# A change to a kernel

A Trainium2 kernel in raw Bass. Each change is traced through the code before it is run; then its result is given, and at the end why.

## The inputs

From the reference program:

~~~python
D_MODEL = 1024
BATCH = 1
SEQ = 256
DEPTH = 2
HEAD_DIM = 64
N_SB_HEADS = 12
SB_WIDTH = N_SB_HEADS * HEAD_DIM
N_MEM_HEADS = 4
MEM_WIDTH = N_MEM_HEADS * HEAD_DIM
MEM_TOKENS = 256
MIX_WIDTH = SB_WIDTH + MEM_WIDTH
POOL_WINDOWS = (2, 4, 8, 16)
N_POOL_GROUPS = len(POOL_WINDOWS)
POOL_WIDTH = SB_WIDTH
POOL_GROUP = POOL_WIDTH // N_POOL_GROUPS
D_FF = -(-8 * D_MODEL // (3 * 256)) * 256
SB_BLOCK = 128
N_A_LAYERS = DEPTH // 2
N_B_LAYERS = DEPTH - N_A_LAYERS
EPS = 1e-6
DEPTH_2 = 1
N_HEADS_A = 8
N_IDX_HEADS = 8
IDX_DIM = 32
TOPK_TOKENS = 256
N_HEADS_B = 8
N_KV_GROUPS_B = 2
HEADS_PER_GROUP = N_HEADS_B // N_KV_GROUPS_B
CMP_BLOCK = 32
CMP_STRIDE = 16
CMP_HIDDEN = 128
SLC_BLOCK = 64
N_SLC_BLOCKS = 16
WINDOW = 512
FORCED_SCORE = 1.0e4
N_BUCKETS = 32
MAX_DISTANCE = 128
D_FF_2 = 4 * D_MODEL
Q_BLOCK_A = 128
Q_BLOCK_B = 64
W_QA = N_HEADS_A * HEAD_DIM
W_KA = HEAD_DIM
W_VA = HEAD_DIM
W_QI = N_IDX_HEADS * IDX_DIM
W_KI = IDX_DIM
W_WI = N_IDX_HEADS
def setup_inputs(seed=0):
    out = dict(first_inputs(seed))
    for name, value in second_inputs(seed + 1).items():
        if name != "x":
            out[name + "_2"] = value
    return out
def setup_inputs(seed=0):
    import zlib
    import numpy as np
    out = dict(_drawn_inputs(seed))
    spreads = {}
    factors = {'mem_norm': 8.0,
     'kv_norm': 2.841,
     'b_norm_mix': 4.897,
     'norm_mix_2': 3.283,
     'cmp_pe_k_2': 8.0,
     'cmp_pe_v_2': 3.078,
     'norm_mlp_2': 3.141,
     'norm_final_2': 2.727}
    for name, (base, spread) in spreads.items():
        noise = np.random.default_rng([zlib.crc32(name.encode()), seed]).standard_normal(out[name].shape)
        drawn = base * np.exp(spread * noise) if base else spread * noise
        out[name] = __import__('jax').numpy.asarray(drawn.astype(out[name].dtype))
    for name, factor in factors.items():
        out[name] = (out[name] * factor).astype(out[name].dtype)
    return out
~~~

## The kernel

This version passes the check below. Parts that the changes do not touch are left out, as marked.

~~~python
from contextlib import ExitStack
import numpy as np
import concourse.bass as bass
from concourse import mybir
S = 256
D = 1024
P = 128
KC = D // P
FF1 = 2816
FF2 = 4096
SB = 768
HD = 64
# ... lines 13 to 16 left out
NEG = -1.0e30
TAKEN = -3.0e38
TABLE_J0 = 255
C_QA, C_KA, C_VA, C_QI, C_KI, C_WI, C_QB, C_KVB, C_GB = 0, 512, 576, 640, 896, 928, 936, 1448, 2216
C_KC, C_VC, C_KS, C_VS, C_KW, C_VW = (C_KVB + 128 * n for n in range(6))
# ... lines 22 to 26 left out
U0, G0, EMPTIED_BY, PAIR = {}, {}, [], []
_u = 0
for _n, _c, _g, _e in JOBS:
    U0[_n], G0[_n] = _u, len(EMPTIED_BY)
# ... lines 31 to 34 left out
def emptied(g, engine):
    return EMPTIED_BY[:g + 1].count(engine)
# ... lines 37 to 44 left out
A0 = {"mem_a": 0, "mem_b": 4, "nsa": 8, "dsa": 24}
O0 = {"mem_a": 0, "sb": 2, "mem_b": 8, "nsa": 10, "dsa": 14}
def build(nc, A):
    fp32, f32r, i32 = mybir.dt.float32, mybir.dt.float32r, mybir.dt.int32
    ACT, ALU, AX = mybir.ActivationFunctionType, mybir.AluOpType, mybir.AxisListType
    ctx = ExitStack()
    with ctx:
        def sem(name):
            return ctx.enter_context(nc.semaphore(name))
        first = (nc.sbuf_base + 31) // 32 * 32
        plan = {"at": 0}
        def place(name, cols, dt=fp32, at=None):
            if at is None:
                at = plan["at"]
                plan["at"] += cols
            return nc.alloc_sbuf_tensor_at(name, [P, cols], dt, offset=first + 4 * at)
        w_lo = place("w_lo", NRAW * UNIT, f32r)
        raw = place("raw", NRAW * UNIT, at=0)
        w_hi = place("w_hi", NRAW * UNIT, f32r)
        x_sb = place("x_sb", 2 * D)
        a_hi = place("a_hi", KC * S, f32r)
        a_lo = place("a_lo", KC * S, f32r)
# ... lines 67 to 72 stand in the diff
        h_hi = place("h_hi", 32 * S, f32r)
        h_lo = place("h_lo", 32 * S, f32r)
        r2 = plan["at"]
        xn = place("xn", 2 * D)
        kvm = place("kvm", 2 * 2 * 512)
        work_b = plan["at"]
# ... lines 79 to 85 stand in the diff
        pct = place("pct", 512)
        cw = place("cw", 706)
        gates = place("gates", 2 * 2 * D, at=r2)
        mlp_a = place("mlp_a", 2 * 1024, at=r2)
        mlp_b = place("mlp_b", 2 * 1024, at=work_b)
        gfin = place("gfin", D, at=work_b)
        assert first + 4 * plan["at"] <= nc.sbuf_usable_end, (first + 4 * plan["at"], nc.sbuf_usable_end)
        cur = {"at": r1}
        def over(name, cols):
            t = place(name, cols, at=cur["at"])
            cur["at"] += cols
            assert cur["at"] <= r2, name
            return t
# ... lines 99 to 105 left out
        stage = over("stage", 512 + 16)
# ... lines 107 to 111 left out
        qB = over("qB", 2 * D)
        qTB = over("qTB", 8 * S)
        kTB = over("kTB", 6 * S)
        mkTB = over("mkTB", 512)
        sbE = over("sbE", 2 * 384)
        sbL = over("sbL", 2 * 384)
        sbW = over("sbW", 2 * 384)
        cur["at"] = r1
# ... lines 120 to 125 stand in the diff
        s_hi, s_lo, s_mm = sem("hi_split"), sem("lo_split"), sem("unit_multiplied")
        s_gact, s_gdve = sem("groups_emptied_act"), sem("groups_emptied_dve")
        s_x, s_mem, s_cst, s_pin, s_out = (sem(n) for n in ("x_loaded", "mem_loaded", "consts_loaded",
                                                                  "pool_loaded", "out_stored"))
        s_tabp, s_tab, s_tabd, s_strip = sem("table_product"), sem("table_copied"), sem("table_stored"), sem("strips_loaded")
        s_gamT, s_gam = sem("gamma_transposed"), sem("gamma_copied")
        s_ssq, s_rst, s_half, s_sig = sem("squares_summed"), sem("rms_inverted"), sem("half_multiplied"), sem("gates_ready")
        s_tp, s_nhi, s_nlo = sem("normed_transposed"), sem("normed_hi"), sem("normed_lo")
        s_dve, s_act = sem("dve_chain"), sem("act_chain")
        s_gfin, s_tin, s_sbc = sem("final_gamma_loaded"), sem("table_inputs_loaded"), sem("sb_consts_loaded")
        s_pool, s_poolc, s_grp = sem("pooled"), sem("pooled_copied"), sem("grouped")
        s_ghi, s_glo = sem("grouped_hi"), sem("grouped_lo")
        s_qk, s_qkc = sem("qk_transposed"), sem("qk_copied")
        s_lg, s_m, s_e, s_p = sem("logits"), sem("row_max"), sem("exps"), sem("probs")
        s_pt, s_ptc, s_pv = sem("probs_transposed"), sem("probsT_copied"), sem("values_mixed")
        s_ohi, s_olo = sem("pair_hi"), sem("pair_lo")
        s_z, s_sbe, s_sbl, s_tri, s_arg, s_wt, s_sbpv = (sem(n) for n in ("sb_scores", "sb_log1p", "sb_softplus",
            "sb_summed", "sb_exponent", "sb_weights", "sb_mixed"))
        s_sg, s_hb, s_ht, s_hhi, s_hlo = (sem(n) for n in ("gate_act", "hidden", "hidden_transposed",
                                                         "hidden_hi", "hidden_lo"))
        s_x2p, s_x2h, s_x2, s_gel, s_cmpp, s_cmpc = (sem(n) for n in ("cmp_tokens", "cmp_hi", "cmp_lo",
            "cmp_gelu", "cmp_kv", "cmp_kv_copied"))
        s_uarg, s_tanh = sem("gelu_arg"), sem("gelu_tanh")
        s_clg, s_clm, s_cex, s_cp, s_cpt, s_cptc = (sem(n) for n in ("cmp_logits", "cmp_shifted", "cmp_exps",
            "cmp_probs", "cmp_probsT", "cmp_probsT_copied"))
# ... lines 151 to 156 stand in the diff
        s_peT, s_pec, s_x2t = sem("embeddings_transposed"), sem("embeddings_copied"), sem("cmp_tokens_transposed")
        def tok(t, cols, T):
            return t[:, T * cols:(T + 1) * cols]
        def ch(t, c, n=1):
# ... lines 161 to 163 left out
        def bank(b, lo=0, hi=512):
            return ps[:, b, lo:hi]
        def pair_banks(q, lo=0, hi=512):
# ... lines 167 to 173 left out
        nmax = [tiny[:, 16 + 2 * n:18 + 2 * n] for n in range(2)]
        rsum = [tiny[:, 20 + 2 * n:22 + 2 * n] for n in range(2)]
        rrec = [tiny[:, 24 + 2 * n:26 + 2 * n] for n in range(2)]
        cmx, csum, crec = (tiny[:, 32 + 16 * n:48 + 16 * n] for n in range(3))
        gb = tiny[:, 80:128]
        wi = tiny[:, 128:144]
        top8 = tiny[:, 144:160]
# ... lines 181 to 192 left out
        def _(sp):
            sp.dma_start(ident[:, :], A["ident"]).then_inc(s_cst, 16)
            sp.dma_start(gamrow[0:NGROW, :], A["gamma_rows"]).then_inc(s_cst, 16)
# ... lines 196 to 238 left out
        def _(pool):
# ... lines 240 to 248 left out
            for n, kv in enumerate(("k", "v")):
                pool.dma_start(per[16 * n:16 * n + 16, :], A[f"cmp_pe_{kv}_2"].rearrange("(j r) d -> j (r d)", r=2))\
                    .then_inc(s_ind, 16)
                pool.dma_start(w2[:, HD * n:HD * n + HD], A[f"cmp_w2_{kv}_2"]).then_inc(s_ind, 16)
            pool.wait_ge(s_mm, U0["down2"] + 1)
            pool.dma_start(gfin[:, :], A["norm_final_2"].partition_broadcast(P)).then_inc(s_gfin, 16)
        @block.scalar
        def _(act):
            A_ = nc.scalar.activation
            chain = [0]
            def link(ins):
                chain[0] += 1
                ins.then_inc(s_act, 1)
                act.wait_ge(s_act, chain[0])
            def split_hi(us, i=0, n=UNIT):
                act.wait_ge(s_raw[us % NRAW], 16 * (us // NRAW + 1) + 16 * i)
                if not (isinstance(i, int) and us + 4 * i < NRAW):
                    act.wait_ge(s_mm, 4 * i + us - NRAW + 1)
                A_(ring(w_hi, us)[:, 0:n], ring(raw, us)[:, 0:n], ACT.Copy).then_inc(s_hi, 1)
# ... lines 268 to 276 left out
            def transposed_hi(k, dsts, banks):
                for r in banks:
                    act.wait_ge(s_tp, 4 * k + r + 1)
                    for j in range(2):
                        for g, hi in dsts:
                            c = 2 * r + j
                            src = bank(4 + r, S * j, S * j + S)
                            if g is None:
                                ins = A_(ch(hi, c), src, ACT.Copy)
                            else:
                                ins = A_(ch(hi, c), src, ACT.Copy, scale=gam[:, g + c:g + c + 1])
                    ins.then_inc(s_nhi, 1)
            def enter_norm(norm, prev, set_, dsts, following):
                split_hi(U0[following])
                split_hi(U0[following] + 1)
                transposed_hi(SET[set_], dsts, (0, 1))
                act.wait_ge(s_gdve, emptied(G0[prev], "dve"))
                squares(norm, x_sb, 0)
# ... lines 295 to 313 stand in the diff
                        a = a0 + i - 1
                        act.wait_ge(s_pt, a + 1)
                        if a >= 2:
                            act.wait_ge(s_pv, a - 1)
                        wd = units[i - 1]["w"][1][1]
# ... lines 319 to 330 stand in the diff
            def presplit(name):
                for j in range(2):
                    split_hi(U0[name] + j)
# ... lines 334 to 336 left out
            def empty_group(g, view, norm, func=ACT.Copy, hi=512):
# ... lines 338 to 340 left out
                ins.then_inc(s_gact, 1)
# ... lines 342 to 359 left out
            def empty_wide(name, dst, units, norm, then):
                act.wait_ge(s_mm, U0[name] + units)
# ... lines 362 to 370 left out
            act.wait_ge(s_mm, U0["mem_a"] + 2)
            empty_group(G0["mem_a"], both(kvm[:, 0:1024], 512, 0), "mem")
            for r in range(4):
                act.wait_ge(s_pool, r + 1)
                A_(poolT[0:96, 512 * r:512 * r + 512], ps[0:96, 4 + r, :], ACT.Copy).then_inc(s_poolc, 1)
            act.wait_ge(s_mm, U0["mem_b"] + 2)
            empty_group(G0["mem_b"], both(kvm[:, 1024:2048], 512, 0), "mem")
            presplit("a_out")
            for c in range(6):
                act.wait_ge(s_grp, c + 1)
                g = 8 * len(GAMMAS) + c
                A_(ch(m_hi, c), bank(c % 4, 0, S), ACT.Copy, scale=gam[:, g:g + 1]).then_inc(s_ghi, 1)
            def q_copy(k, dst, b, scale):
                act.wait_ge(s_qk, k + 1)
                A_(dst, bank(b), ACT.Copy, scale=scale).then_inc(s_qkc, 1)
            act.wait_ge(s_tabp, 1)
# ... lines 387 to 393 stand in the diff
                def body(bs, i, last=False, final=False):
                    b_of = bs + 2 * i
                    if not last:
                        for q in range(1 if final else 2):
                            split_hi(U0[name] + 2 * bs + 2 + q, i)
                        act.wait_ge(s_mm, U0[name] + 2 * bs + 2 + 4 * i)
                        if not isinstance(b_of, int) or b_of >= 2:
                            act.wait_ge(s_gdve, emptied(G0[name] - 1, "dve") + b_of - 1)
                        for T in range(2):
                            g0 = 1024 * (bs % 2) + 256 * T
                            ins = A_(mlp_a[:, g0:g0 + 256], bank(2 * PAIR[G0[name] + bs] + T, 0, 256), ACT.Sigmoid,
                                     scale=rst[norm][:, T:T + 1])
# ... lines 406 to 408 left out
                    if last or not isinstance(b_of, int) or b_of >= 1:
                        b = bs - 1
                        act.wait_ge(s_ht, done + b + 1 + 2 * i)
                        A_(h_hi[:, bass.ds(512 * b + 1024 * i, 512)], bank(4 + b % 2), ACT.Copy).then_inc(s_hhi, 1)
# ... lines 413 to 427 left out
            for b in range(3):
# ... lines 429 to 431 left out
                act.wait_ge(s_mm, U0["kv"] + 2 * b + 2)
# ... lines 433 to 440 left out
            for i in range(NSB + 3):
                if i < NSB:
# ... lines 443 to 446 left out
                    link(A_(e, bank(L0 + i % 4, 0, 384), ACT.Abs))
                    link(A_(e, e, ACT.Exp, scale=-1.0))
                    A_(e, e, ACT.Ln, bias=1.0).then_inc(s_sbe, 1)
                if 1 <= i <= NSB:
                    act.wait_ge(s_arg, i)
                    w = sbW[:, 384 * ((i - 1) % 2):384 * ((i - 1) % 2) + 384]
# ... lines 453 to 459 stand in the diff
            gated_act("b_gu", 11, "b_ffn")
            rest("b_down", 11)
            enter_norm("final1", "b_down", "mix2", [(GCOL["norm_mix_2"], a_hi)], "front")
# ... lines 463 to 467 left out
            for b in range(5):
                us = U0["front"] + 2 * b + 2
# ... lines 470 to 477 left out
                act.wait_ge(s_mm, min(us, U0["cmp"]))
                n = 512 if b < 4 else 192
                empty_group(G0["front"] + b, both(front, W_FRONT, 512 * b, n), "front", hi=n)
            act.wait_ge(s_gact, emptied(G0["front_rest"], "act"))
            A_(gb.rearrange("p (t n) -> p t n", t=2), both(front, W_FRONT, C_GB, 24), ACT.Sigmoid).then_inc(s_gb, 1)
            act.preload_act_table(ACT.Exp)
            act.wait_ge(s_peT, 1)
            A_(peT, bank(6, 0, 32), ACT.Copy).then_inc(s_pec, 1)
            act.wait_ge(s_x2p, 1)
            A_(x2h, pb[:, 0:960], ACT.Copy).then_inc(s_x2h, 1)
# ... lines 488 to 490 left out
            def index_relu(h):
# ... lines 492 to 494 left out
                A_(pt[:, 512 * (h % 2):512 * (h % 2) + 512], bank(L0 + h % 2), ACT.Relu).then_inc(s_rl, 1)
# ... lines 496 to 498 left out
            A_(gth, ga2, ACT.Tanh).then_inc(s_tanh, 1)
# ... lines 500 to 503 left out
            A_(vcmp, bank(7, 0, 128), ACT.Copy).then_inc(s_cmpc, 1)
            for h in range(4, 8):
                index_relu(h)
            def gate_block(b):
                act.wait_ge(s_mm, U0["gates"] + 2 * b + 2)
                empty_group(G0["gates"] + b, both(gates, 2 * D, 512 * b), "front")
            act.wait_ge(s_clm, 1)
            A_(pc_v, pc_v, ACT.Exp).then_inc(s_cex, 1)
            split_hi(U0["gates"] + 2)
            act.wait_ge(s_cpt, 1)
# ... lines 514 to 526 stand in the diff
            presplit("branch_b")
            split_hi(U0["out2"])
            transposed_hi(SET["branches"], [(None, a_hi)], (0, 1))
            split_hi(U0["out2"] + 1)
# ... lines 531 to 534 left out
            def up2(bs, i, last=False, final=False):
                b_of = bs + 2 * i
                if not last:
                    for q in range(1 if final else 2):
                        split_hi(U0["up2"] + 2 * bs + 2 + q, i)
                    act.wait_ge(s_mm, U0["up2"] + 2 * bs + 2 + 4 * i)
                    if not isinstance(b_of, int) or b_of >= 2:
                        act.wait_ge(s_hb, b_of - 1)
                    for T in range(2):
                        r0 = 1024 * (bs % 2) + 512 * T
                        ins = A_(mlp_a[:, r0:r0 + 512], bank(2 * PAIR[G0["up2"] + bs] + T), ACT.Relu,
                                 scale=rst["mlp2"][:, T:T + 1])
                    ins.then_inc(s_gact, 1)
# ... lines 548 to 564 left out
            for nb in range(2):
                act.wait_ge(s_gdve, emptied(G0["down2"] + nb, "dve"))
                squares("final2", x_sb, nb)
        @block.vector
        def _(dve):
            V = nc.vector
            chain = [0]
            def link(ins):
                chain[0] += 1
                ins.then_inc(s_dve, 1)
                dve.wait_ge(s_dve, chain[0])
# ... lines 576 to 599 left out
            def transposed_lo(k, dsts, banks):
                for r in banks:
                    dve.wait_ge(s_nhi, 4 * k + r + 1)
                    for j in range(2):
                        for g, hi, lo in dsts:
                            c = 2 * r + j
                            src, h = bank(4 + r, S * j, S * j + S), ch(hi, c).bitcast(fp32)
# ... lines 607 to 612 left out
            def half_done(name, nb, units):
                if nb == 0:
                    dve.wait_ge(s_half, HALF[name] + 1)
                else:
                    dve.wait_ge(s_mm, U0[name] + units)
            def add_to_x(name, units, nb):
                half_done(name, nb, units)
                v = x_sb[:, :].rearrange("p (t n) -> p t n", t=2)[:, :, 512 * nb:512 * nb + 512]
                V.tensor_tensor(v, v, pair_banks(PAIR[G0[name] + nb]), ALU.add).then_inc(s_gdve, 1)
            def enter_norm(norm, prev, units, set_, dsts, following):
                split_lo(U0[following])
                split_lo(U0[following] + 1)
                add_to_x(prev, units, 0)
                transposed_lo(SET[set_], dsts, (0,))
                add_to_x(prev, units, 1)
                transposed_lo(SET[set_], dsts, (1, 2, 3))
                inverse_rms(norm).then_inc(s_rst, 1)
            def pair_lo(end):
                o, c = end
# ... lines 632 to 678 stand in the diff
            link(V.memset(pc[:, :], 0.0))
            dve.wait_ge(s_gam, 1)
            g1, g2 = GCOL["norm_mix_2"], GCOL["final_norm"]
            V.tensor_tensor(gam[:, g1:g1 + 8], gam[:, g1:g1 + 8], gam[:, g2:g2 + 8], ALU.mult).then_inc(s_dve, 1)
            chain[0] += 1
# ... lines 684 to 701 left out
            for c in range(6):
                dve.wait_ge(s_ghi, c + 1)
                g = 8 * len(GAMMAS) + c
                V.scalar_tensor_tensor(ch(m_lo, c), bank(c % 4, 0, S), gam[:, g:g + 1], ch(m_hi, c).bitcast(fp32),
                                       ALU.mult, ALU.subtract).then_inc(s_glo, 1)
            softmax_units("mem_a", MEM_UNITS["mem_a"])
            rest("a_out", 4)
            def gated_dve(name, done, norm):
                def body(bs, i, last=False, final=False):
                    b_of = bs + 2 * i
                    if not last:
# ... lines 713 to 717 left out
                        def times(dst, lo, sem_):
# ... lines 719 to 796 left out
            for n in range(2):
                dve.wait_ge(s_x2t, n + 1)
                for par in range(2):
                    for g in range(2):
                        src = ps[64 * par:64 * par + 64, 4 + n, S * g + par:S * g + par + 1]
                        src = bass.AP(src.tensor, src.offset, [src.ap[0], [2, 16], [16, 15]])
                        pe_ = peT[64 * par:64 * par + 64, 16 * n:16 * n + 1]
                        pe_ = bass.AP(pe_.tensor, pe_.offset, [pe_.ap[0], [1, 16], [0, 15]])
                        dst = pb[64 * par:64 * par + 64, 480 * n:480 * n + 480]\
# ... lines 806 to 820 left out
            def index_sum(h):
# ... lines 822 to 824 left out
                for T in range(2):
                    r = pt[:, 512 * (h % 2) + 256 * T:512 * (h % 2) + 256 * T + 256]
                    s_ = sc[:, 256 * T:256 * T + 256]
# ... lines 828 to 837 left out
            V.tensor_tensor(gel, gth, ga1, ALU.mult).then_inc(s_gel, 1)
# ... lines 839 to 842 left out
            for T in range(2):
                for odd in range(2):
# ... lines 845 to 848 left out
                    src = bank(4 + odd, 60 * T, 60 * T + 60).rearrange("p (h n) -> p h n", h=4)
# ... lines 850 to 858 left out
            link(V.tensor_scalar(csum, csum, 1.0e-30, None, ALU.max))
            link(V.reciprocal(crec, csum))
            dve.wait_ge(s_gb, 1)
            link(V.tensor_tensor(crec.rearrange("p (t n) -> p t n", t=2), crec.rearrange("p (t n) -> p t n", t=2),
                                 gb.rearrange("p (t n) -> p t n", t=2)[:, :, 0:8], ALU.mult))
            V.tensor_tensor(pc_v, pc_v, per_row(crec), ALU.mult).then_inc(s_cp, 1)
            split_lo(U0["gates"] + 2)
# ... lines 866 to 888 stand in the diff
            dve.wait_ge(s_sig, 1)
            for nb in range(2):
                v = gv[:, :, 512 * nb:512 * nb + 512]
                V.tensor_tensor(v, v, pair_banks(PAIR[G0["branch_a"] + nb]), ALU.mult).then_inc(s_gdve, 1)
# ... lines 893 to 895 left out
            for nb in range(2):
# ... lines 897 to 899 left out
                V.tensor_tensor(vb, vb, pair_banks(PAIR[G0["branch_b"] + nb]), ALU.mult).then_inc(s_gdve, 1)
                dve.wait_ge(s_gdve, emptied(G0["branch_b"] + nb, "dve"))
                V.tensor_tensor(va, va, vb, ALU.add).then_inc(s_mx, 1)
# ... lines 903 to 907 left out
            def up2(bs, i, last=False, final=False):
                b_of = bs + 2 * i
                if not last:
                    for q in range(1 if final else 2):
                        split_lo(U0["up2"] + 2 * bs + 2 + q, i)
                    dve.wait_ge(s_gact, emptied(G0["up2"] - 1, "act") + b_of + 1)
# ... lines 914 to 940 left out
        def _(pe):
            MM = nc.tensor.matmul
            def group_free(g):
                before = [h for h in range(g) if PAIR[h] == PAIR[g]]
                if before:
                    e = EMPTIED_BY[before[-1]]
                    pe.wait_ge(s_gact if e == "act" else s_gdve, emptied(before[-1], e))
            def mult_pieces(us, pieces, parts, first, last, before=None, need=None):
                wp = [ring(t, us) for t in (w_hi, w_lo)]
                for n, (c, b, wd, off) in enumerate(pieces):
                    if before and n in before:
                        before[n]()
                    if need:
                        need(c)
                    for pn, (ap_, wp_) in enumerate(PASSES):
                        for T in range(2):
                            ins = MM(ps[:, b + T, 0:wd], chT(parts[ap_], c, T), wp[wp_][:, off:off + wd],
                                     start=(c == first and pn == 0), stop=(c == last and pn == 2))
                return ins
            def block_unit(us, i, q, g, parts, wd=512, nk=4, before=None, need=None):
                pe.wait_ge(s_lo, us + 1 + 4 * i)
                mult_pieces(us, [(nk * q + k, 2 * PAIR[g], wd, wd * k) for k in range(nk)], parts, 0, KC - 1,
                            before, need).then_inc(s_mm, 1)
            def wide_job(name, n, parts, c0=0, before=None, need=None, tail=None, between=None):
# ... lines 965 to 985 left out
                for j in range(first_j, last_j):
                    us = U0[name] + j
# ... lines 988 to 993 left out
                    if j == n - 1 and name in HALF:
# ... lines 995 to 998 left out
                        columns(j, 1, (1,)).then_inc(s_mm, 1)
                    else:
                        mult_pieces(us, pieces, parts, *lim, before=calls, need=need)\
                            .then_inc(s_mm, 1)
                if last_j < n:
                    pe.wait_ge(s_lo, U0[name] + n - 1)
                    columns(n - 2, 0)
                    columns(n - 2, 1, (0,))
                    pe.wait_ge(s_lo, U0[name] + n)
                    columns(n - 1, 0).then_inc(s_half, 1)
                    columns(n - 2, 1, (1,)).then_inc(s_mm, 1)
# ... lines 1010 to 1012 left out
                    columns(n - 1, 1, (1,)).then_inc(s_mm, 1)
# ... lines 1014 to 1026 left out
            def flips(src, banks):
                for r in banks:
                    for j in range(2):
                        c = 2 * r + j
                        for T in range(2):
                            ins = nc.tensor.transpose(bank(4 + r, S * j + P * T, S * j + P * T + P),
                                                      src(T)[:, P * c:P * c + P], ident[:, :])
                    ins.then_inc(s_tp, 1)
            def x_flips(prev, nb):
                def call():
# ... lines 1037 to 1048 stand in the diff
                    if i + 1 < n:
                        ahead(i + 1)
                    if 1 <= i <= n:
                        a, u = a0 + i - 1, units[i - 1]
                        pe.wait_ge(s_p, a + 1)
                        if a >= 2:
                            pe.wait_ge(s_ptc, a - 1)
                        src = pb[:, 512 * (a % 2):512 * (a % 2) + 512]
                        for lo, to in u["tr"]:
                            ins = nc.tensor.transpose(bank(TB + a % 2, to, to + P), src[:, lo:lo + P], ident[:, :])
                        ins.then_inc(s_pt, 1)
                    if 2 <= i < n + 2:
                        a, u = a0 + i - 2, units[i - 2]
                        pe.wait_ge(s_ptc, a + 1)
                        if u["pair"][1] and u["pair"][0] >= 2:
# ... lines 1064 to 1071 stand in the diff
            pe.wait_ge(s_x, 16)
            flips(lambda T: tok(x_sb, D, T), range(4))
            pe.wait_ge(s_gam, 1)
            def mem_flip(r):
# ... lines 1076 to 1083 left out
            pe.wait_ge(s_gact, emptied(G0["in"] + 1, "act"))
# ... lines 1085 to 1093 left out
            pe.wait_ge(s_gact, emptied(G0["mem_b"], "act"))
# ... lines 1095 to 1118 left out
            pe.wait_ge(s_dve, 3)
            MM(ps[0:16, 6, 0:512], relb[0:33, :], onehot[0:33, :], start=True, stop=True).then_inc(s_tabp, 1)
            two_chunks(4, lambda c, T: tok(projA, D, T)[:, SB + P * c:SB + P * c + P])
            two_chunks(5, mem_keys(0))
            def mem_attention(stage, l, qT, mkT):
                def logits(h, u, b):
                    r = slice(64 * (h % 2), 64 * (h % 2) + 64)
                    for T in range(2):
                        ins = MM(bank(b, S * T, S * T + S), qT[r, S * (h // 2) + P * T:S * (h // 2) + P * T + P],
                                 mkT[r, S * (h // 2):S * (h // 2) + S], start=True, stop=True)
                    return ins
                def values(h, u, p_, o):
                    for M in range(2):
                        v0 = 1024 * l + 512 * M + 256 + HD * h
# ... lines 1133 to 1139 stand in the diff
            mem_attention("mem_a", 0, qTA, mkTA)
            pe.wait_ge(s_olo, 2)
            wide_job("a_out", 4, MH, tail=x_flips("a_out", 0))
            def gated_pe(name, done, set_, prev):
                need = normed(set_)
                def mult(bs, i):
# ... lines 1146 to 1148 left out
                    else:
                        pe.wait_ge(s_gdve, emptied(G0[name] - 1, "dve") + b_of - 1)
# ... lines 1151 to 1155 left out
                def flip(bs, i, bound=False):
                    b_of = bs + 2 * i
                    pe.wait_ge(s_gdve, emptied(G0[name] - 1, "dve") + b_of + 1)
# ... lines 1159 to 1267 left out
            for n in range(2):
                us = U0["cmp"] + n
# ... lines 1270 to 1276 left out
                ins.then_inc(s_mm, 1)
# ... lines 1278 to 1300 left out
            def q_head(slot0, h, T):
                return TT[64 * (h % 2):64 * (h % 2) + 64, S * (slot0 + h // 2) + P * T:S * (slot0 + h // 2) + P * T + P]
# ... lines 1303 to 1309 left out
            block_job("gates", 1, AH)
            pe.wait_ge(s_cp, 1)
            for hh in range(2):
                for T in range(2):
                    ins = nc.tensor.transpose(bank(7, S * hh + P * T, S * hh + P * T + P),
# ... lines 1315 to 1345 stand in the diff
                def call():
                    pe.wait_ge(s_mx, nb + 1)
                    flips(lambda T: tok(gates, 2 * D, T), (2 * nb, 2 * nb + 1))
                return call
            wide_job("branch_b", 2, MH, c0=4, tail=mix_flips(0))
            wide_job("out2", 4, AH, before={0: {2: mix_flips(1)}}, need=normed("branches"), tail=x_flips("out2", 0))
            up_need = normed("mlp2")
            def up_mult(bs, i):
# ... lines 1354 to 1356 left out
                else:
                    pe.wait_ge(s_gact, emptied(G0["up2"] - 1, "act") + b_of - 1)
# ... lines 1359 to 1386 left out
WHOLE, CAUSAL = ((0, 256), (256, 512)), ((0, 128), (128, 384))
def units_of(o0, chunk0, heads):
    out = []
    for h, branches in enumerate(heads):
        for n, b in enumerate(branches):
            end = h % 2 == 1 and n == len(branches) - 1
            out.append({"bias": None, "sel": False, "gate": None, "cmp": False, "head": h, "first": n == 0,
                        "last": n == len(branches) - 1, "pair": (o0 + h // 2, h % 2 == 0 and n == 0),
# ... lines 1395 to 1413 stand in the diff
    i = np.arange(P)
    le = (i[:, None] < i[None, :]).astype(np.float32)
    one = np.ones((P, P), np.float32)
    tri = -(i[:, None] >= i[None, :]).astype(np.float32)
    neg = np.where(le > 0, 0.0, NEG).astype(np.float32)
# ... lines 1419 to 1478 left out
~~~

## The check

Each version is built for the chip and then run in the instruction-level simulator with its race detector on. The run must end, and the outputs must be finite and agree with the reference within bounds. A version can fail by a data race, a semaphore race, a deadlock, NaN or inf, wrong values, a read of memory that it has not written, or a refusal by the build. The simulator fills memory that was never written with NaN and refuses most reads of bytes that still belong to an earlier tile.

## Change 1, to the kernel above

~~~diff
--- before.py
+++ after.py
@@ -67,6 +67,7 @@
         m_hi = place("m_hi", KC * S, f32r)
         m_lo = place("m_lo", KC * S, f32r)
         ident = place("ident", P)
+        ident_r = place("ident_r", P, f32r)
         gam = place("gam", NGROW + 2)
         tiny = place("tiny", 256)
         r1 = plan["at"]
@@ -79,7 +80,7 @@
         pb = place("pb", 2 * 512)
         pt = place("pt", 2 * 512)
         sc = place("sc", 512)
-        sel = place("sel", 512)
+        sel = place("sel", 512, f32r)
         sbc = place("sbc", 2 * P + 768, at=plan["at"] - 1024)
         caus = place("caus", 512)
         pc = place("pc", 512)
@@ -120,6 +121,7 @@
         strip = over("strip", 16 * 384)
         front = over("front", 2 * W_FRONT)
         TT = over("TT", 16 * S)
+        prob = over("prob", 3 * 384)
         ps = ctx.enter_context(nc.psum_tensor("ps", [P, 8, 512], fp32))
         L0, TB, OB = 4, 6, 2
         s_raw = [sem(f"raw_loaded{i}") for i in range(NRAW)]
@@ -151,6 +153,8 @@
         s_gb, s_ix, s_rl, s_ac = (sem(n) for n in ("head_gates", "index_products", "index_relu",
                                                        "index_summed"))
         s_mx = sem("branches_mixed")
+        s_sel = sem("selection_ready")
+        s_idr = sem("identity_rounded")
         s_fin = sem("final_rows")
         s_ind = sem("cmp_inputs_loaded")
         s_gm = sem("gated_product")
@@ -295,19 +299,18 @@
                 transposed_hi(SET[set_], dsts, (2, 3))
                 act.wait_ge(s_gdve, emptied(G0[prev] + 1, "dve"))
                 squares(norm, x_sb, 1)
-            def softmax_units(stage, units, psum_logits, beside=None):
+            def softmax_units(stage, units):
                 a0, n = A0[stage], len(units)
                 for i in range(n + 3):
                     if i < n:
                         a = a0 + i
                         act.wait_ge(s_m, a + 1)
                         w = units[i]["w"]
-                        if psum_logits and a >= 2:
+                        if a >= 2:
                             act.wait_ge(s_pt, a - 1)
                         for T in range(2):
-                            dst = pb[:, 512 * (a % 2) + w[T][0]:512 * (a % 2) + w[T][1]]
-                            src = bank(L0 + a % 2, *w[T]) if psum_logits else dst
-                            ins = A_(dst, src, ACT.Exp, bias=nmax[a % 2][:, T:T + 1],
+                            ins = A_(pb[:, 512 * (a % 2) + w[T][0]:512 * (a % 2) + w[T][1]],
+                                     bank(L0 + a % 2, *w[T]), ACT.Exp, bias=nmax[a % 2][:, T:T + 1],
                                      accum_out=rsum[a % 2][:, T:T + 1])
                         ins.then_inc(s_e, 1)
                     if 1 <= i <= n:
@@ -319,12 +322,12 @@
                         A_(pt[:, 512 * (a % 2):512 * (a % 2) + wd], bank(TB + a % 2, 0, wd), ACT.Copy).then_inc(s_ptc, 1)
                     if i >= 3 and units[i - 3]["end"] is not None:
                         pair_hi(units[i - 3]["end"], s_pv, a0 + i - 2)
-                    if beside:
-                        beside(i)
             def pair_hi(end, sem_, val):
                 o, c = end
                 act.wait_ge(sem_, val)
                 A_(ch(m_hi, c), bank(OB + o % 2, 0, S), ACT.Copy).then_inc(s_ohi, 1)
+            act.wait_ge(s_cst, 32)
+            A_(ident_r[:, :], ident[:, :], ACT.Copy).then_inc(s_idr, 1)
             act.wait_ge(s_gamT, 1)
             A_(gam[:, 0:NGROW], bank(0, 0, NGROW), ACT.Copy).then_inc(s_gam, 1)
             act.wait_ge(s_gam, 1)
@@ -387,7 +390,7 @@
             A_(stage[0:16, 0:512], ps[0:16, 6, 0:512], ACT.Copy).then_inc(s_tab, 1)
             q_copy(0, qTA[:, :], 4, HD ** -0.5)
             q_copy(1, mkTA[:, :], 5, 1.0)
-            softmax_units("mem_a", MEM_UNITS["mem_a"], True)
+            softmax_units("mem_a", MEM_UNITS["mem_a"])
             rest("a_out", 4)
             def gated_act(name, done, norm):
                 act.wait_ge(s_rst, NORM[norm] + 1)
@@ -453,7 +456,7 @@
                     A_(w, w, ACT.Exp).then_inc(s_wt, 1)
                 if i >= 3 and (i - 3) % 2:
                     pair_hi((O0["sb"] + (i - 3) // 2, (i - 3) // 2), s_sbpv, i - 2)
-            softmax_units("mem_b", MEM_UNITS["mem_b"], True)
+            softmax_units("mem_b", MEM_UNITS["mem_b"])
             rest("b_out", 4)
             enter_norm("b_ffn", "b_out", "b_ffn", [(GCOL["b_norm_ffn"], a_hi)], "b_gu")
             act.preload_act_table(ACT.Sigmoid)
@@ -514,13 +517,28 @@
             A_(pct[:, :], bank(7), ACT.Copy).then_inc(s_cptc, 1)
             split_hi(U0["gates"] + 3)
             gate_block(0)
-            def beside(i):
+            n, a0 = len(CAUSAL_UNITS), A0["nsa"]
+            for i in range(n + 5):
+                if i < n:
+                    a = a0 + i
+                    act.wait_ge(s_m, a + 1)
+                    for T, (lo, hi) in enumerate(CAUSAL):
+                        v = prob[:, 384 * (a % 3) + lo:384 * (a % 3) + hi]
+                        ins = A_(v, v, ACT.Exp, bias=nmax[a % 2][:, T:T + 1], scale=-1.0,
+                                 accum_out=rsum[a % 2][:, T:T + 1])
+                    ins.then_inc(s_e, 1)
                 if i in GATE_EMPTY:
                     gate_block(GATE_EMPTY[i])
+                if 2 <= i < n + 2:
+                    a = a0 + i - 2
+                    act.wait_ge(s_pt, a + 1)
+                    act.wait_ge(s_pv, a - 1)
+                    A_(pt[:, 512 * (a % 2):512 * (a % 2) + 384], bank(TB + a % 2, 0, 384), ACT.Copy).then_inc(s_ptc, 1)
+                if 4 <= i < n + 4 and CAUSAL_UNITS[i - 4]["end"] is not None:
+                    pair_hi(CAUSAL_UNITS[i - 4]["end"], s_pv, a0 + i - 3)
                 if i in GATE_SPLIT:
                     split_hi(U0["gates"] + GATE_SPLIT[i])
-            softmax_units("nsa", NSA_UNITS, False, beside)
-            softmax_units("dsa", DSA_UNITS, False)
+            act.wait_ge(s_gact, emptied(G0["gates"] + 3, "act"))
             for n in range(2):
                 v = both(gates, 2 * D, D * n, D)
                 A_(v, v, ACT.Sigmoid).then_inc(s_sig, 1)
@@ -632,47 +650,25 @@
                 dve.wait_ge(s_ohi, o + 1)
                 V.tensor_tensor(ch(m_lo, c), bank(OB + o % 2, 0, S), ch(m_hi, c).bitcast(fp32),
                                 ALU.subtract).then_inc(s_olo, 1)
-            def softmax_units(stage, units, beside=None):
+            def softmax_units(stage, units):
                 a0, n = A0[stage], len(units)
                 for i in range(n + 3):
                     if i < n:
-                        a, u = a0 + i, units[i]
+                        a = a0 + i
                         dve.wait_ge(s_lg, a + 1)
-                        if u["bias"] is None:
-                            V.tensor_reduce(nmax[a % 2], bank(L0 + a % 2).rearrange("p (t n) -> p t n", t=2),
-                                            AX.X, ALU.max, negate=True).then_inc(s_m, 1)
-                        else:
-                            dve.wait_ge(s_pt, a - 1)
-                            rows = [pb[:, 512 * (a % 2) + lo:512 * (a % 2) + hi] for lo, hi in u["w"]]
-                            for T, (lo, hi) in enumerate(u["w"]):
-                                b0 = 384 * u["bias"] + TABLE_J0 + 128 * T
-                                add = V.tensor_tensor(rows[T], bank(L0 + a % 2, lo, hi),
-                                                      strip[:, b0:b0 - (hi - lo):-1], ALU.add)
-                            link(add)
-                            if u["sel"]:
-                                for T in range(2):
-                                    n_ = 128 + 128 * T
-                                    add = V.tensor_tensor(rows[T], rows[T], sel[:, 256 * T:256 * T + n_], ALU.add)
-                                link(add)
-                            for T in range(2):
-                                ins = V.tensor_reduce(nmax[a % 2][:, T:T + 1], rows[T], AX.X, ALU.max, negate=True)
-                            ins.then_inc(s_m, 1)
+                        V.tensor_reduce(nmax[a % 2], bank(L0 + a % 2).rearrange("p (t n) -> p t n", t=2),
+                                        AX.X, ALU.max, negate=True).then_inc(s_m, 1)
                     if 1 <= i <= n:
                         a, u = a0 + i - 1, units[i - 1]
                         dve.wait_ge(s_e, a + 1)
                         r = rrec[a % 2]
                         link(V.reciprocal(r, rsum[a % 2]))
-                        if u["gate"] is not None:
-                            g = gb.rearrange("p (t n) -> p t n", t=2)[:, :, u["gate"]]
-                            link(V.tensor_tensor(r, r, g, ALU.mult))
                         for T, (lo, hi) in enumerate(u["w"]):
                             v = pb[:, 512 * (a % 2) + lo:512 * (a % 2) + hi]
                             ins = V.tensor_scalar(v, v, r[:, T:T + 1], None, ALU.mult)
                         ins.then_inc(s_p, 1)
                     if i >= 3 and units[i - 3]["end"] is not None:
                         pair_lo(units[i - 3]["end"])
-                    if beside:
-                        beside(i)
             V.memset(relb[32:33, :], NEG).then_inc(s_dve, 1)
             V.memset(cw[:, 60:80], 0.0).then_inc(s_dve, 1)
             chain[0] += 2
@@ -866,23 +862,58 @@
             split_lo(U0["gates"] + 3)
             dve.wait_ge(s_ac, 8)
             link(V.tensor_tensor(sc[:, :], sc[:, :], caus[:, :], ALU.add))
-            def top_round():
-                for T in range(2):
-                    last = V.max(top8[:, 8 * T:8 * T + 8], sc[:, 256 * T:256 * T + 256])
-                link(last)
-                for T in range(2):
-                    s_ = sc[:, 256 * T:256 * T + 256]
-                    last = V.match_replace(s_, top8[:, 8 * T:8 * T + 8], s_, TAKEN)
-                link(last)
-            def beside(i):
+            def marked(ins):
+                chain[0] += 1
+                ins.then_inc(s_dve, 1)
+                return chain[0]
+            n, a0 = len(CAUSAL_UNITS), A0["nsa"]
+            replaced = 0
+            for i in range(n + 5):
+                if 1 <= i <= n:
+                    a = a0 + i - 1
+                    dve.wait_ge(s_e, a + 1)
+                    inverted = marked(V.reciprocal(rrec[a % 2], rsum[a % 2]))
+                if i < n:
+                    a, u = a0 + i, CAUSAL_UNITS[i]
+                    dve.wait_ge(s_lg, a + 1)
+                    if i >= 3:
+                        dve.wait_ge(s_pt, a - 2)
+                    for T, (lo, hi) in enumerate(CAUSAL):
+                        b0 = 384 * u["bias"] + TABLE_J0 + 128 * T
+                        ins = V.tensor_tensor_reduce(prob[:, 384 * (a % 3) + lo:384 * (a % 3) + hi],
+                                                     bank(L0 + a % 2, lo, hi), strip[:, b0:b0 - (hi - lo):-1],
+                                                     -1.0, -NEG, ALU.add, ALU.min, nmax[a % 2][:, T:T + 1])
+                    ins.then_inc(s_m, 1)
+                if i in TOP_STEPS:
+                    if replaced:
+                        dve.wait_ge(s_dve, replaced)
+                    for T, (lo, hi) in enumerate(KEYS):
+                        ins = V.max(top8[:, 8 * T:8 * T + 8], sc[:, lo:hi])
+                    found = marked(ins)
+                if 1 <= i <= n:
+                    a, u = a0 + i - 1, CAUSAL_UNITS[i - 1]
+                    dve.wait_ge(s_dve, inverted)
+                    for T, (lo, hi) in enumerate(CAUSAL):
+                        v = prob[:, 384 * (a % 3) + lo:384 * (a % 3) + hi]
+                        r = rrec[a % 2][:, T:T + 1]
+                        if u["gate"] is None:
+                            ins = V.tensor_scalar(v, v, r, None, ALU.mult)
+                        else:
+                            g = 24 * T + u["gate"]
+                            ins = V.tensor_scalar(v, v, r, gb[:, g:g + 1], ALU.mult, ALU.mult)
+                    ins.then_inc(s_p, 1)
+                if i in TOP_STEPS:
+                    dve.wait_ge(s_dve, found)
+                    for T, (lo, hi) in enumerate(KEYS):
+                        ins = V.match_replace(sc[:, lo:hi], top8[:, 8 * T:8 * T + 8], sc[:, lo:hi], TAKEN)
+                    replaced = marked(ins)
+                if i == TOP_STEPS[-1] + 1:
+                    dve.wait_ge(s_dve, replaced)
+                    V.tensor_scalar(sel[:, :], sc[:, :], TAKEN, NEG, ALU.not_equal, ALU.mult).then_inc(s_sel, 1)
+                if 4 <= i < n + 4 and CAUSAL_UNITS[i - 4]["end"] is not None:
+                    pair_lo(CAUSAL_UNITS[i - 4]["end"])
                 if i in GATE_SPLIT:
                     split_lo(U0["gates"] + GATE_SPLIT[i])
-                if i in TOP_STEPS:
-                    top_round()
-                if i == TOP_STEPS[-1] + 1:
-                    link(V.tensor_scalar(sel[:, :], sc[:, :], TAKEN, NEG, ALU.not_equal, ALU.mult))
-            softmax_units("nsa", NSA_UNITS, beside)
-            softmax_units("dsa", DSA_UNITS)
             gv = gates[:, :].rearrange("p (t n) -> p t n", t=2)
             split_lo(U0["branch_b"])
             dve.wait_ge(s_mm, U0["branch_a"] + 2)
@@ -1037,12 +1068,12 @@
                     pe.wait_ge(s_gdve, emptied(G0[prev] + nb, "dve"))
                     flips(lambda T: tok(x_sb, D, T), (2 * nb, 2 * nb + 1))
                 return call
-            def softmax_units(stage, units, logits, values, free, beside=None):
+            def softmax_units(stage, units, logits, values):
                 a0, n = A0[stage], len(units)
                 def ahead(i):
                     a = a0 + i
-                    if i >= 2 or stage == "dsa":
-                        pe.wait_ge(free, a - 1)
+                    if i >= 2:
+                        pe.wait_ge(s_e, a - 1)
                     logits(i, units[i], L0 + a % 2).then_inc(s_lg, 1)
                 ahead(0)
                 for i in range(n + 3):
@@ -1064,8 +1095,6 @@
                             pe.wait_ge(s_olo, u["pair"][0] - 1)
                         values(i - 2, u, pt[:, 512 * (a % 2):512 * (a % 2) + 512], OB + u["pair"][0] % 2)\
                             .then_inc(s_pv, 1)
-                    if beside:
-                        beside(i)
             MH, AH, HH = (m_hi, m_lo), (a_hi, a_lo), (h_hi, h_lo)
             pe.wait_ge(s_cst, 32)
             nc.tensor.transpose(bank(0, 0, NGROW), gamrow[0:NGROW, :], ident[0:NGROW, 0:NGROW]).then_inc(s_gamT, 1)
@@ -1133,7 +1162,7 @@
                         ins = MM(ps[64 * (h % 2):64 * (h % 2) + 64, o, 0:S], kvm[:, v0:v0 + HD],
                                  p_[:, S * M:S * M + S], start=(M == 0), stop=(M == 1))
                     return ins
-                softmax_units(stage, MEM_UNITS[stage], logits, values, s_e)
+                softmax_units(stage, MEM_UNITS[stage], logits, values)
             pe.wait_ge(s_qkc, 2)
             pe.wait_ge(s_glo, 6)
             pe.wait_ge(s_tab, 1)
@@ -1315,31 +1344,59 @@
                                               pc[:, S * T + P * hh:S * T + P * hh + P], ident[:, :])
             ins.then_inc(s_cpt, 1)
             pe.wait_ge(s_cptc, 1)
-            def beside(i):
+            def gate_piece(n):
+                u, k = 2 + n // 4, n % 4
+                us, g = U0["gates"] + u, G0["gates"] + u // 2
+                if n % 8 == 0:
+                    group_free(g)
+                if k == 0:
+                    pe.wait_ge(s_lo, us + 1)
+                ins = mult_pieces(us, [(4 * (u % 2) + k, 2 * PAIR[g], 512, 512 * k)], AH, 0, KC - 1)
+                if k == 3:
+                    ins.then_inc(s_mm, 1)
+            pe.wait_ge(s_idr, 1)
+            n, a0 = len(CAUSAL_UNITS), A0["nsa"]
+            for i in range(n + 3):
+                if i < n:
+                    a, u = a0 + i, CAUSAL_UNITS[i]
+                    h, b = u["head"], L0 + a % 2
+                    if i >= 2:
+                        pe.wait_ge(s_m, a - 1)
+                    k_ = TT[64 * (h % 2):64 * (h % 2) + 64, S * u["k"]:S * u["k"] + S]
+                    if u["sel"]:
+                        pe.wait_ge(s_sel, 1)
+                    for T, (lo, hi) in enumerate(CAUSAL):
+                        ins = MM(bank(b, lo, hi), q_head(u["q"], h, T), k_[:, 0:hi - lo], start=True,
+                                 stop=not u["sel"])
+                        if u["sel"]:
+                            ins = MM(bank(b, lo, hi), ident_r[:, :], sel[:, S * T:S * T + hi - lo], start=False,
+                                     stop=True)
+                    ins.then_inc(s_lg, 1)
+                if 2 <= i < n + 2:
+                    a = a0 + i - 2
+                    pe.wait_ge(s_p, a + 1)
+                    pe.wait_ge(s_ptc, a - 1)
+                    for c in range(3):
+                        ins = nc.tensor.transpose(bank(TB + a % 2, P * c, P * c + P),
+                                                  prob[:, 384 * (a % 3) + P * c:384 * (a % 3) + P * c + P], ident[:, :])
+                    ins.then_inc(s_pt, 1)
                 if i in GATE_STEPS:
-                    u = GATE_STEPS[i]
-                    if u % 2 == 0:
-                        group_free(G0["gates"] + u // 2)
-                    block_unit(U0["gates"] + u, 0, u % 2, G0["gates"] + u // 2, AH)
-            def causal_attention(stage, units, q_slot, beside=None):
-                def logits(i, u, b):
-                    h = u["head"]
-                    k_ = TT[64 * (h % 2):64 * (h % 2) + 64, S * u["k"]:S * u["k"] + S]
-                    MM(bank(b, 0, P), q_head(q_slot, h, 0), k_[:, 0:P], start=True, stop=True)
-                    return MM(bank(b, P, P + S), q_head(q_slot, h, 1), k_, start=True, stop=True)
-                def values(i, u, p_, o):
-                    h = u["head"]
-                    out = ps[64 * (h % 2):64 * (h % 2) + 64, o, 0:S]
+                    gate_piece(GATE_STEPS[i])
+                if i >= 3:
+                    a, u = a0 + i - 3, CAUSAL_UNITS[i - 3]
+                    h, o = u["head"], u["pair"][0]
+                    pe.wait_ge(s_ptc, a + 1)
+                    if u["pair"][1]:
+                        pe.wait_ge(s_olo, o - 1)
+                    p_ = pt[:, 512 * (a % 2):512 * (a % 2) + 512]
+                    out = ps[64 * (h % 2):64 * (h % 2) + 64, OB + o % 2, 0:S]
                     if u["cmp"]:
                         q0 = 32 * (h % 4)
                         MM(out, vcmp[q0:q0 + 15, HD * (h // 4):HD * (h // 4) + HD],
                            pct[q0:q0 + 15, S * (h // 4):S * (h // 4) + S], start=True, stop=False)
                     v = [tok(front, W_FRONT, T)[:, u["v"]:u["v"] + HD] for T in range(2)]
                     MM(out, v[0], p_[:, 0:S], start=u["first"] and not u["cmp"], stop=False)
-                    return MM(out[:, P:S], v[1], p_[:, S:S + P], start=False, stop=u["last"])
-                softmax_units(stage, units, logits, values, s_m, beside)
-            causal_attention("nsa", NSA_UNITS, 4, beside)
-            causal_attention("dsa", DSA_UNITS, 0)
+                    MM(out[:, P:S], v[1], p_[:, S:S + P], start=False, stop=u["last"]).then_inc(s_pv, 1)
             pe.wait_ge(s_olo, O0["dsa"] + 4)
             wide_job("branch_a", 2, MH)
             def mix_flips(nb):
@@ -1395,19 +1452,17 @@
                         "end": (o0 + h // 2, chunk0 + h // 2) if end else None, **b})
     return out
 TR_WHOLE = [(256 * T + 128 * M, 256 * M + 128 * T) for M in range(2) for T in range(2)]
-TR_CAUSAL = [(0, 0), (128, 128), (256, 256)]
 MEM_UNITS = {s: units_of(O0[s], 6, [[{"w": WHOLE, "tr": TR_WHOLE}]] * 4) for s in ("mem_a", "mem_b")}
-NSA_UNITS = units_of(O0["nsa"], 4, [[
-    {"w": CAUSAL, "tr": TR_CAUSAL, "bias": 8 + h, "gate": 8 + h, "k": 12 + h // 4, "v": C_VS + HD * (h // 4),
-     "cmp": True},
-    {"w": CAUSAL, "tr": TR_CAUSAL, "bias": 8 + h, "gate": 16 + h, "k": 14 + h // 4, "v": C_VW + HD * (h // 4)}]
-    for h in range(8)])
-DSA_UNITS = units_of(O0["dsa"], 0, [[
-    {"w": CAUSAL, "tr": TR_CAUSAL, "bias": h, "sel": True, "k": 10, "v": C_VA}] for h in range(8)])
-GATE_STEPS = {2 * u - 3: u for u in range(2, 8)}
-GATE_SPLIT = {3: 4, 5: 5, 7: 6, 9: 7, 11: 8, 17: 9}
-GATE_EMPTY = {4 * b: b for b in range(1, 4)}
-TOP_STEPS = range(2, 18, 2)
+KEYS = ((0, 128), (256, 512))
+CAUSAL_UNITS = units_of(O0["nsa"], 4, [[
+    {"bias": 8 + h, "gate": 8 + h, "k": 12 + h // 4, "v": C_VS + HD * (h // 4), "q": 4, "cmp": True},
+    {"bias": 8 + h, "gate": 16 + h, "k": 14 + h // 4, "v": C_VW + HD * (h // 4), "q": 4}]
+    for h in range(8)]) + units_of(O0["dsa"], 0, [[
+        {"bias": h, "sel": True, "k": 10, "v": C_VA, "q": 0}] for h in range(8)])
+GATE_STEPS = {n + n // 8: n for n in range(24)}
+GATE_EMPTY = {9 * b - 1: b for b in range(1, 4)}
+GATE_SPLIT = {3: 4, 6: 5, 10: 6, 12: 7, 15: 8, 19: 9}
+TOP_STEPS = (0, 1, 2, 4, 5, 7, 8, 9)
 assert len(TOP_STEPS) == S // 4 // 8
 def _constants():
     import math
~~~

### Trace

1. Diff in order.
 - Placement: `ident_r` (128 f32r columns) is new, `sel` becomes f32r, and `prob` (3 × 384) goes after `TT` in the overlay.
 - Semaphores: `s_sel` and `s_idr`.
 - ACT: `softmax_units` serves only the mem stages. `ident_r` is written once. One loop of n + 5 trips handles 24 causal units.
 - DVE: the mem loop is trimmed. The causal loop uses `tensor_tensor_reduce`, `marked`, top rounds at `TOP_STEPS` and `sel`.
 - PE: the mem loop is trimmed. `gate_piece` works in quarter units, `sel` is added by a matmul, and transposes come two trips later.
 - Tables: `CAUSAL_UNITS`, `KEYS`, `GATE_*`, `TOP_STEPS`.

2. Overlay space. `strip` 6144 + `front` 2·W_FRONT + `TT` 4096 + `prob` 1152. The blocks 4·512 + 192 give W_FRONT = 2240, so the sum is 6144 + 4480 + 4096 + 1152 = 15872. `h_hi` and `h_lo` span 16384 columns. The assertion in `over` holds with 512 columns left.

3. Total space. UNIT = 2048 and NRAW = 4 are inferred from 4 × 512 pieces and the 4-per-trip ring.
 - w_lo + w_hi 16384, x_sb 2048, a 4096, m 4096, ident and ident_r 256: 26880.
 - `gam` is NGROW + 2, at most 130 since its rows lie on partitions; tiny 256: at most 27266.
 - h 16384, xn 2048, kvm 2048: 47746. pb and pt 2048, sc and sel 1024: 50818. caus, pc, pct 1536: 52354. cw 706: 53060.
 - That is 212240 bytes, against about 208 KiB = 212992. At least 752 bytes remain for `sbuf_base`, whose value is not printed. It probably fits, but the margin is thin.

4. Does `prob` overwrite live bytes? Relative to r1 it is columns 14720 to 15872, which is `h_lo` 6528 to 7680. The first FFN fills only 22 · 256 = 5632 columns of `h_lo`. The first overlay's tensors were read long before. `up2` fills those columns only after `branch_b` and `out2`. Views in the left-out lines cannot be inspected.

5. `tensor_tensor_reduce(prob, bank, strip, -1.0, -NEG, add, min, nmax)`. One operand is in PSUM and one in SBUF, so the rule on two PSUM inputs is kept. With scale before the reduction, out = -(logit + bias). The accumulator is min(1e30, out), the negated maximum. ACT computes exp(-1·out + nmax) = exp(logit - max). A masked element holds 1e30 or 2e30 and gives 0. The diagonal keeps every row of the nsa units finite, and in the dsa units a selected causal key does. The Trainium skill does not say how this builder orders the arguments; read this way the values agree.

6. Selection by matmul. T = 0 writes bank columns 0:128 with start, then adds `sel[:, 0:128]` with start=False. T = 1 then starts on 128:384. The Trainium skill's PSUM page says a start clears the bits of the whole bank, but T = 0's sum is already complete, so nothing later accumulates on it. `ident_r.T @ sel` is `sel`. Its values are 0 or about -1e30, so f32r rounding is harmless. Both operands have f32r writers: ACT's Copy under `s_idr` and DVE's `tensor_scalar` under `s_sel`. PE waits on both.

7. Top rounds. There are 8 entries × 8 values = 64 = S // 4. `KEYS` restricts T = 0 to 0:128. Queries 0 to 127 see no later key, and PE reads only `sel[:, 0:128]` there. `V.max` waits `replaced`, `match_replace` waits `found`, and `sel` at trip 10 waits `replaced`. `s_dve` is incremented only by DVE and in order, so waiting for an older count stays valid. PE first needs `s_sel` at unit 16.

8. Three slots of `prob`. Trip 3 (a = 11) writes slot 11 % 3 = 2, last used by a = 8. `s_pt >= a - 2 = 9` means unit 8 is transposed. Trip 12 (a = 20) waits 18, so unit 17 is done. Trip 23 (a = 31) waits 29, so unit 28 is done. The slot is free each time.

9. Small tiles.
 - `nmax[a % 2]`: before the write, DVE waited `s_e >= a`, so ACT finished unit a - 1 and with it a - 2.
 - `rsum`: ACT's write for a follows `s_m >= a + 1`. That follows the DVE wait on `inverted` for a - 2 one trip earlier.
 - `rrec`: the writer of unit a - 1 follows unit a - 3's scaling, with the next reciprocal's wait between them. Its reader waits `inverted`.
 - Gate: `g = 24 * T + u["gate"]` names the same column of `gb` as the old view, and both scalars are fp32. `s_gb` is waited earlier.

10. PSUM. Logits alternate banks 4 and 5, and `s_m >= a - 1` shows DVE has read unit a - 2. At a = 8 and 9 the earlier readers are `index_relu`, ordered by `s_cptc`, and the compressed logits, ordered by `s_cp`. Transposes use banks 6 and 7 with `s_ptc >= a - 1`. At a = 9 bank 7 held the source of `pct`, ordered by `s_cptc`. `pt` is rewritten after `s_pv >= a - 1`. Chunk positions 0, 128, 256 equal the old TR_CAUSAL.

11. Output banks. A pair o starts after `s_olo >= o - 1`. For o = 12 the first values are at PE trip 11 and need 11, supplied by pair 10's `pair_lo` at DVE trip 7. For o = 16 PE trip 23 needs 15, supplied at DVE trip 21 by pair 14. The last pair's unit 23 is handled at trip 27 < 29.

12. Gate pieces. Keys are 0..7, 9..16, 18..25, inside n + 3 = 27. Unit 2 runs c = 0..3 and unit 3 runs c = 4..7, so start and stop match `block_unit`. ACT empties at 8, 17, 26, after PE trips 7, 16, 25. PE's `group_free` at 9 and 18 follows those. Splits at 3, 6, 10, 12 serve units 4 to 7, needed at 9, 13, 18, 22. Slot frees: unit 6 needs unit 2 done (trip 3), unit 8 needs unit 4 (trip 12, split at 15), unit 9 needs unit 5 (trip 16, split at 19).

13. Could the engines lock? PE trip i needs s_m(i - 2), s_p(i - 2), s_ptc(i - 3). Those come from DVE trips i - 2 and i - 1 and ACT trip i - 1. DVE trip i needs s_lg(i), s_e(i - 1), s_pt(i - 3). ACT trip i needs s_m(i), then s_pt(i - 2) from PE trip i, then s_pv(i - 4). In DVE trip 10 the split waits for ACT's split of the same trip. ACT reaches it after s_pt(8), which needs s_p(8) from DVE trip 9. No cycle forms.

14. Removed waits. The dsa entry wait on s_m is replaced by the continuous count (8 + 16 = 24). The `link`s on `pb` have no data left to guard. ACT's own wait `emptied(G0["gates"] + 3, "act")` covers the read of `gates` before the Sigmoid.

15. Weighing. No fault followed from any printed line. The riskiest new access is DVE's overwrite of a `prob` slot, closed by `dve.wait_ge(s_pt, a - 2)`. What remains open is the thin SBUF margin, the semantics of `tensor_tensor_reduce`, and unseen views. The forecast is that the version passes.

Verdict before the run: it passes the check (chance of passing: 82 in 100).

### Result

The version passed the check. It also gave the right result on a Trainium2 chip.

## Why change 1 passed

A near version failed with a data race:

~~~text
RaceCondition: Single-core race (core 0)
READ(gates_74) without proper synchronization with prior op WRITE(gates_74) which is Activation instruction #506, but this READ is only synchronized with Activation instructions through #504.
Prior Instruction I-1532 : ACT Activation wait:S[rms_inverted]>=7 out=[dt.float32@gates_74_set+1536:[[4096, 128], [1, 512]]] in=[dt.float32@ps_set:[[4096, 128], [1, 512]], 0, dt.float32@tiny_60_set+178:[[256, 128], [1, 1]], 0] func=ActivationFunctionType.Copy 
[cut]
~~~

From that version to this one:

~~~diff
--- before.py
+++ after.py
@@ -539,4 +539,5 @@
                 if i in GATE_SPLIT:
                     split_hi(U0["gates"] + GATE_SPLIT[i])
+            act.wait_ge(s_gact, emptied(G0["gates"] + 3, "act"))
             for n in range(2):
                 v = both(gates, 2 * D, D * n, D)
~~~

The easiest place to break was the end of ACT's merged causal loop. `GATE_EMPTY = {9 * b - 1: b for b in range(1, 4)}` puts `gate_block(3)` at trip 26. The last `pt` copy is at trip 25, and trip 27 has only a `pair_hi`, whose `s_pv` wait proves no more than that copy. The Sigmoid over `gates` follows at once. The added `act.wait_ge(s_gact, emptied(G0["gates"] + 3, "act"))` makes ACT wait for its own copies.

The near version lacks only that line. Its message names Activation #506, a Copy into `gates` at +1536, which is 512 · 3, so block 3. It says the read was synchronized only through #504, likely the trip-25 `pt` copy; the Sigmoid as reader is likely too.

The rule, that queue order on ACT is not completion, comes from the message. The skill's PSUM page calls ScalarE's queue strict FIFO, which gives issue order, and the VectorE page measured a stale ScalarE accumulator output used as the next op's `scale`. A full-tile ACT read after write is not measured there.

In the kernel before the change, the last emptying came at trip 12 of the nsa loop. Later `s_ptc` to `s_pv` round trips back to ACT covered it.

The trace in hindsight. Step 14 decided it: "ACT's own wait `emptied(G0["gates"] + 3, "act")` covers the read of `gates` before the Sigmoid", which is the line the near version lacks. It did not work out why older waits no longer reach trip 26. Steps 7 to 13 recount correctly: 8 rounds of 8 values, `prob` slots at a = 11, 20 and 31, and gate pieces at trips 0 to 7, 9 to 16 and 18 to 25. The byte sum 53060 · 4 = 212240 also holds. Step 3 inferred UNIT and NRAW, step 5 guessed the argument order of `tensor_tensor_reduce`, and step 4 could not see left-out views. The pass settles that the build fits and that the values agree within the check.

To carry over. When an engine's loop is rescheduled so that its last writes move to the final trips, check which wait by the same engine proves those writes complete before it reads them back. Count what each later wait transitively covers rather than relying on queue order.
